# A change to a kernel

A Trainium2 kernel in raw Bass. Each change is traced through the code before it is run; then its result is given, and at the end why.

## The inputs

From the reference program:

~~~python
D_MODEL = 1024
BATCH = 1
SEQ = 512
DEPTH = 1
NORM_EPS = 1e-6
N_MOD = 6
RW_HEADS = 8
RW_HEAD_DIM = 64
RW_WIDTH = RW_HEADS * RW_HEAD_DIM
RW_DECAY_LORA = 64
RW_AAA_LORA = 64
RW_GATE_LORA = 128
RW_GN_EPS = 64e-5
RW_COLS = 3 * RW_WIDTH + RW_DECAY_LORA + RW_AAA_LORA + RW_GATE_LORA
NSA_HEADS = 8
NSA_KV_GROUPS = 2
NSA_HPG = NSA_HEADS // NSA_KV_GROUPS
NSA_HEAD_DIM = 64
NSA_WIDTH = NSA_HEADS * NSA_HEAD_DIM
NSA_KV_WIDTH = NSA_KV_GROUPS * NSA_HEAD_DIM
NSA_N_BRANCH = 3
NSA_COLS = NSA_WIDTH + 6 * NSA_KV_WIDTH + NSA_N_BRANCH * NSA_HEADS
CMP_LEN = 32
CMP_STRIDE = 16
CMP_RATIO = CMP_LEN // CMP_STRIDE
CMP_HIDDEN = 256
SEL_BLK = 64
SEL_RATIO = SEL_BLK // CMP_STRIDE
SEL_TOPN = 16
WINDOW = 512
Q_BLK = 128
ROPE_THETA = 10000.0
MASK_NEG = -1e30
SEL_FORCE = 1e9
N_BRANCHES = 2
MERGE_COLS = N_BRANCHES * D_MODEL
IN_COLS = RW_COLS + NSA_COLS + MERGE_COLS
N_EXPERT_GROUPS = 4
EXPERTS_PER_GROUP = 8
N_EXPERTS = N_EXPERT_GROUPS * EXPERTS_PER_GROUP
~~~

The reference program's inputs, by name, type and shape:

~~~text
x: float32 [1, 512, 1024]
c: float32 [1, 1024]
w_ada: float32 [1, 1024, 6144]
b_ada: float32 [1, 6144]
norm_mix_g: float32 [1, 1024]
w_in: float32 [1, 1024, 5144]
rwkv_mu: float32 [1, 1792]
rwkv_w0: float32 [1, 512]
rwkv_w2: float32 [1, 64, 512]
rwkv_a0: float32 [1, 512]
rwkv_a2: float32 [1, 64, 512]
rwkv_g2: float32 [1, 128, 512]
rwkv_kk: float32 [1, 512]
rwkv_ka: float32 [1, 512]
rwkv_rk: float32 [1, 8, 64]
rwkv_ln_w: float32 [1, 512]
rwkv_ln_b: float32 [1, 512]
cmp_pe_k: float32 [1, 32, 64]
cmp_w1_k: float32 [1, 2048, 256]
cmp_w2_k: float32 [1, 256, 64]
cmp_pe_v: float32 [1, 32, 64]
cmp_w1_v: float32 [1, 2048, 256]
cmp_w2_v: float32 [1, 256, 64]
p_rwkv: float32 [1, 512, 1024]
p_nsa: float32 [1, 512, 1024]
w_out: float32 [1, 1024, 1024]
norm_ffn_g: float32 [1, 1024]
w_router_grp: float32 [1, 1024, 4]
b_router_grp: float32 [1, 4]
w_router_exp: float32 [1, 1024, 32]
b_router_exp: float32 [1, 32]
moe_w_gate: float32 [1, 32, 1024, 512]
moe_w_up: float32 [1, 32, 1024, 512]
moe_w_down: float32 [1, 32, 512, 1024]
norm_final_g: float32 [1024]
~~~

## The kernel

This version passes the check below. Parts that the changes do not touch are left out, as marked.

~~~python
from contextlib import ExitStack
import numpy as np
import concourse.bass as bass
from concourse import mybir
P = 128
D = 1024
T = 512
NT = T // P
KD = D // P
RW = 512
HEADS = 8
HD = 64
CT = RW // P
RW_COLS = 3 * RW + 64 + 64 + 128
ZT_TILES = RW_COLS // P
NSA0 = RW_COLS
GATE0 = NSA0 + 512 + 6 * 128 + 24
IN_COLS = GATE0 + 2 * D
NCMP = 31
E = 32
EG = 8
NG = 4
EH = 512
HALF = P // 2
NPAIR = E // 2
OVER = 2 * T // HALF - 1
NBLK = NPAIR + OVER
R = 9
R2 = 6
RP = 3
FRONT = 5
SLOT = 4096
NEG = -1e30
F32 = mybir.dt.float32
BF16 = mybir.dt.bfloat16
I32 = mybir.dt.int32
U32 = mybir.dt.uint32
ALU = mybir.AluOpType
ACT = mybir.ActivationFunctionType
AX = mybir.AxisListType.X
def constants():
    f = np.float32
    i = np.arange(P)
    parts = {}
# ... lines 45 to 50 stand in the diff
        same = (i[:, None] % HD // (2 * m)) == (half_of[None, :] // (2 * m))
        parts[f"lvl{n}"] = same & (i[:, None] % (2 * m) < m) & (half_of[None, :] % (2 * m) >= m)
    parts["lvlid"] = i[:, None] % HD == half_of[None, :]
    head_of = np.arange(RW) // HD
    parts["headsums"] = (head_of.reshape(CT, P).T[:, :, None] == np.arange(HEADS)).reshape(P, CT * HEADS)
# ... lines 56 to 62 stand in the diff
    ang = (np.arange(T, dtype=f)[:, None] * inv[None, :]).astype(f)
    cos, sin = np.cos(ang).astype(f), np.sin(ang).astype(f)
    tile = lambda a: a.reshape(NT, P, -1).transpose(1, 0, 2).reshape(P, -1)
    parts["cos"], parts["sin"] = tile(cos), tile(sin)
    end = np.arange(NCMP) * 16 + 31
    parts["ccos"] = np.tile(cos[end].T, (4, 1)) * f(0.5)
    parts["csin"] = np.concatenate([-sin[end].T, sin[end].T] * 2) * f(0.5)
    seen = np.concatenate([end, [T]])[None, :] <= np.arange(T)[:, None]
    parts["cmask"] = tile(np.where(seen, 0.0, NEG))
    parts["cseen"] = tile(seen.any(1, keepdims=True).astype(f))
    parts["expert"] = np.broadcast_to(np.arange(E), (P, E))
    parts["expert_down"] = np.broadcast_to(E - np.arange(E), (P, E))
    parts["group_down"] = np.broadcast_to(NG - np.arange(NG), (P, NG))
    parts["group_down_of"] = np.broadcast_to(NG - np.arange(E) // EG, (P, E))
    parts["iota"] = np.broadcast_to(i, (P, P))
    parts["place"] = i[:, None]
    parts["steps"] = np.broadcast_to(HALF * np.arange(1, T // HALF), (P, T // HALF - 1))
    parts["tile_down"] = np.broadcast_to(NT - np.tile(np.arange(NT), 2), (P, 2 * NT))
    parts["entry_down"] = np.broadcast_to(2 * NT - np.arange(2 * NT), (P, 2 * NT))
    late = lambda k: 2 if k == "headspread" else 1 if k.startswith("lvl") else 0
    at, cols, n, common = {}, [], 0, 0
    for k in sorted(parts, key=late):
        at[k] = (n, n + parts[k].shape[1])
        n += parts[k].shape[1]
        common = common if late(k) else n
        cols.append(parts[k].astype(f))
    return np.concatenate(cols, 1), at, common
def stream_units(A):
    ada = A["w_ada"][0].rearrange("(p k) n -> p k n", k=KD)
    win = A["w_in"][0].rearrange("(p k) n -> p k n", k=KD)
    units = []
    def ada_unit(u):
        units.append((f"ada{u}", [(0, P, (KD, 512), ada[:, :, 512 * u:512 * u + 512])]))
    def win_unit(name, c0, n):
        units.append((name, [(0, P, (KD, n), win[:, :, c0:c0 + n])]))
    def rows_unit(name, u, c0):
        units.append((f"{name}{u}", [(0, P, (1, D), ada[:, 4 * u + h:4 * u + h + 1, c0:c0 + D]) for h in range(4)]))
    for u in range(2):
        rows_unit("sc", u, D)
    units.append(("zr0", [(0, P, (4, 512), win[:, 4 * h:4 * h + 4, 0:512]) for h in range(2)]))
    for u in range(2):
        rows_unit("sh", u, 0)
# ... lines 105 to 130 left out
def build(nc, A, out):
    consts_np, at, NC = constants()
    units = stream_units(A)
    index = {name: n for n, (name, _) in enumerate(units)}
    NU = len(units)
    where = [0, 2, 1, 0, 2] + [n % RP for n in range(FRONT, NU - 2)] + [RP, RP + 1]
    total, arrived, fills, turn_of = [0] * R, [], [0] * R, []
    for n, (_, parts) in enumerate(units):
        total[where[n]] += 16 * len(parts) if n >= FRONT else 0
        arrived.append(total[where[n]])
        turn_of.append(fills[where[n]])
        fills[where[n]] += 1
    fills[R2 - 1] += 1
    fills[0] += 1
    with ExitStack() as top:
        stage_sems = []
        def sem(name):
            stage_sems.append(nc.alloc_semaphore(name))
            return stage_sems[-1]
        def end_stage():
            nc.clear_and_free_semaphores(stage_sems)
            nc.all_engine_barrier()
            stage_sems.clear()
        def alloc(ctx, name, shape, dt=F32):
            return ctx.enter_context(nc.sbuf_tensor(name, shape, dt))
        def sb(name, shape, dt=F32):
            return alloc(top, name, shape, dt)
        ring = sb("ring", [P, RP, SLOT])
        more = []
        cst = sb("cst", [P, NC])
        ones_bf = sb("ones_bf", [P, P], BF16)
        strict_bf = sb("strict_bf", [P, P], BF16)
        mod = sb("mod", [P, 6, D])
        mcol = sb("mcol", [P, 2, KD])
        ps = top.enter_context(nc.psum_tensor("ps", [P, 8, 512], F32))
        gates_dram = nc.dram_tensor("gates_dram", [2, T, D], F32).ap()
        mod_dram = nc.dram_tensor("mod_dram", [1, 2, D], F32).ap()
        u2_dram = nc.dram_tensor("u2_dram", [T, D], F32).ap()
        y_dram = nc.dram_tensor("y_dram", [2 * T, D], F32).ap()
        def C(name):
            a, b = at[name]
# ... lines 172 to 178 stand in the diff
        def slot(name, k, n):
            return ring_slot(where[index[name]])[:, 0:k * n].rearrange("p (k n) -> p k n", k=k)
        def need(eng, name):
            n = index[name]
            eng.wait_ge(unit_in[where[n]], arrived[n])
        def give_back(eng, name):
            eng.sem_inc(unit_free[where[index[name]]], 1)
        def load_units(eng, first, last):
            for n in range(first, last):
                if turn_of[n]:
                    eng.wait_ge(unit_free[where[n]], turn_of[n])
                at_ = 0
                for m, (p0, np_, (k, w), src) in enumerate(units[n][1]):
                    landed = s_part[n][m] if n < FRONT else unit_in[where[n]]
                    eng.dma_start(ring_slot(where[n])[p0:p0 + np_, at_:at_ + k * w].rearrange("p (k n) -> p k n", k=k), src)\
                       .then_inc(landed, 16)
                    if n < FRONT:
                        at_ += k * w
        def warm(pe, n=8):
            for _ in range(n):
                pe.matmul(ps[:, 7, :], C("ident"), cst[:, 0:T], start=True, stop=True)
        class Chain:
            def __init__(self, eng, s):
                self.eng, self.s, self.n = eng, s, 0
            def __call__(self, ins):
                self.n += 1
                ins.then_inc(self.s, 1)
                self.eng.wait_ge(self.s, self.n)
        mixers = top.enter_context(ExitStack())
        zrT = alloc(mixers, "zrT", [P, ZT_TILES, T])
        par = alloc(mixers, "par", [P, 34])
        rwkv = top.enter_context(ExitStack())
        vt = alloc(rwkv, "vt", [P, NT, RW])
        bt = alloc(rwkv, "bt", [P, CT, T])
        bonus = alloc(rwkv, "bonus", [P, NT, HEADS])
        carry = alloc(rwkv, "carry", [P, CT, NT - 1])
        NL = at["headspread"][0] - NC
        late = alloc(rwkv, "late", [P, NL])
        attn = top.enter_context(ExitStack())
        x = zrT[:, 0:8, :].rearrange("p (i a) n -> p i (a n)", a=2)
        kcvc = alloc(attn, "kcvc", [P, 2, T])
# ... lines 220 to 266 left out
        DK = -float(np.exp(-0.5))
        def chunks(ap):
            return ap.rearrange("p (c t) -> p c t", c=NT)
        s_c, s_h, s_small = sem("s_c"), sem("s_h"), sem("s_small")
        s_csig, s_dve, s_bf, s_par, s_parT = sem("s_csig"), sem("s_dve"), sem("s_bf"), sem("s_par"), sem("s_parT")
        s_acc, s_modp, s_mod, s_zp, s_ze, s_zbz, s_shift = (sem(f"s_{x}") for x in
            "acc modp mod zp ze zbz shift".split())
        c_ld, c_pe, c_kc, c_blk, c_g1, c_th, c_h, c_kT, c_dve, c_v0 = (
            sem(f"c_{n}") for n in "ld pe kc blk g1 th h kT dve v0".split())
        c_fill = sem("c_fill")
        s_gd = [sem(f"s_gd{n}") for n in range(2)]
        (w_ld, w_th, w_kk, w_sq, w_ss, w_lp, w_e, w_rk, w_use, w_b, w_A, w_rn, w_pool, w_job,
         w_jobA, w_jobD) = (
            sem(f"w_{n}") for n in "ld th kk sq ss lp e rk use b A rn pool job jobA jobD".split())
        junk1 = ps[:, 6:8, :].rearrange("p b n -> p (b n)")
        s_bz, s_bias = sem("s_bz"), sem("s_bias")
        s_ak, s_pk, s_csil = sem("s_ak"), sem("s_pk"), sem("s_csil")
        acc1 = early[:, 0:2 * D]
        warm_root = alloc(stage1, "warm_root", [P, 1])
        first_shift = alloc(stage1, "first_shift", [P, 4])
        s_u3, s_wa, s_wz, s_rb = (sem(f"s_{n}") for n in "u3 wa wz rb".split())
        x_sq, x_ms, x_rt, x_rs, x_sc, x_T, x_ev, s_u1 = (sem(f"x_{n}") for n in "sq ms rt rs sc T ev u1".split())
        xss, xms, xrt, xrs = (n1s[:, n, :] for n in range(4))
        ztiles = [("T", f"zr{t // 4}", t, P * (t % 4)) for t in range(ZT_TILES)]
        ztiles += [("q", "q", i, 0) for i in range(NT)]
        ztiles += [("T", "kcvc", ZT_TILES + t, P * t) for t in range(2)]
        ztiles += [("kv", "kv", i, 0) for i in range(NT)]
        ztiles += [("gl", None, 0, 0)]
        zg0 = len(ztiles)
        ztiles += [("zg", f"zg{b}{j}", i, 0) for j in range(2) for b in range(2) for i in range(NT)]
        ztiles.insert(zg0 + 1, ("gs", None, 0, 0))
        zg_of = {n: m for m, n in enumerate(n for n, t in enumerate(ztiles) if t[0] == "zg")}
        last_of = {u: n for n, (_, u, _, _) in enumerate(ztiles) if u}
        ada_at, u, now = [], 4, 0
        for _, name, _, _ in ztiles:
            ada_at.append([])
            now = index[name] if name else now
            while u < 12 and index[f"ada{u}"] < now + RP - 1:
                ada_at[-1].append(u)
                u += 1
        ada_at = [[]] + ada_at[:-1]
        ada_later = [[], []] + ada_at[:-2]
        jobs = [(9, "H", 0), (11, "S", 0), (12, "S", 1), (13, "S", 2), (14, "S", 3), (14, "V", 0), (15, "V", 1),
                (16, "V", 2), (16, "V", 3), (17, "W", 0), (17, "A", 0), (19, "W", 1), (19, "A", 1), (20, "B", 0),
                (21, "W", 2), (21, "A", 2), (23, "B", 1), (24, "P", 0), (25, "W", 3), (25, "A", 3), (27, "B", 2), (28, "B", 3),
                (36, "K", 0), (37, "X", 0), (38, "C", 0), (39, "K", 1), (40, "X", 1), (41, "C", 1)]
        job_at = {(kind, c): k for k, (_, kind, c) in enumerate(jobs)}
        by_act = [sum(kind in "HVWAK" for _, kind, _ in jobs[:k + 1]) for k in range(len(jobs))]
        by_dve = [sum(kind in "SBPXC" for _, kind, _ in jobs[:k + 1]) for k in range(len(jobs))]
        def jobs_after(n, kinds):
            return [(k, kind, c) for k, (at_, kind, c) in enumerate(jobs) if at_ == n and kind in kinds]
        def side(k):
            return ps[:, 6 + k % 2, :]
        scan_at, outs_at, exp_at = ({a: c for c, a in enumerate(t)} for t in
                                    ((18, 20, 22, 26), (19, 21, 23, 27), (18, 20, 22, 26)))
        with nc.Block() as block:
            @block.sync
# ... lines 324 to 331 stand in the diff
                for parity in range(2):
                    for g in range(2):
                        sp.dma_start(kc2[HD * parity:HD * parity + HD, :, g, 0:T - parity],
                                     kcvc[HD * g:HD * g + HD, :, parity:T]).then_inc(c_kc, 16)
                load_units(sp, index["w1k"], index["w1v"] + 1)
                for n in range(2):
                    sp.wait_ge(s_gd[n], 16 * 8)
            @block.gpsimd
            def _(pool):
                link = Chain(pool, w_pool)
                pool.dma_start(gcol[:, :], A["norm_mix_g"][0].rearrange("(p k) -> p k", k=KD)).then_inc(s_small, 16)
                pool.dma_start(bcol[:, :, :], A["b_ada"][0, 0:2 * D].rearrange("(s p k) -> p s k", s=2, k=KD))\
                    .then_inc(s_small, 16)
                pool.dma_start(wgl[:, :, :], A["w_in"][0].rearrange("(p k) n -> p k n", k=KD)
                               [:, :, NSA0 + 1280:NSA0 + 1312]).then_inc(s_small, 16)
                pool.memset(mod[:, 2:6, :], 0.0).then_inc(s_bz, 1)
                row = 0
                for name in ("rwkv_mu", "rwkv_w0", "rwkv_a0", "rwkv_kk", "rwkv_ka"):
                    v = A[name].rearrange("a (t p) -> (a t) p", p=P)
                    pool.dma_start(parr[row:row + v.shape[0], :], v).then_inc(s_par, 16)
                    row += v.shape[0]
                pool.dma_start(parr[row:row + CT, :], A["rwkv_rk"][0].rearrange("(t h) d -> t (h d)", h=2))\
                    .then_inc(s_par, 16)
# ... lines 355 to 363 stand in the diff
                pool.dma_start(lora[0:HD, :], A["rwkv_w2"][0]).then_inc(w_ld, 16)
                pool.dma_start(lora[HD:P, :], A["rwkv_a2"][0]).then_inc(w_ld, 16)
                for n, name in enumerate(("k", "v")):
                    pool.dma_start(pe_rows[:, n, :], A[f"cmp_pe_{name}"][0].rearrange("(l q) d -> l (q d)", q=2))\
                        .then_inc(c_ld, 16)
                    pool.dma_start(w2[:, 2 * n, :, :], A[f"cmp_w2_{name}"][0].rearrange("(t f) d -> f t d", t=2))\
                        .then_inc(c_ld, 16)
                for n in range(2):
                    pool.dma_start(w2[:, 1, :, 32 * n:32 * n + 32],
                                   A["cmp_w2_k"][0].rearrange("(t f) d -> f t d", t=2)[:, :, 32 - 32 * n:64 - 32 * n])\
                        .then_inc(c_ld, 16)
                pool.memset(vrep[:, :], 0.0).then_inc(c_v0, 1)
                pool.memset(kcT[:, :], 0.0).then_inc(c_v0, 1)
                pool.memset(zb[:, :, 0:1], 0.0).then_inc(s_zbz, 1)
                pool.wait_ge(s_small, 48)
                pool.wait_ge(s_par, 96)
                pool.wait_ge(w_ld, 64)
                pool.wait_ge(c_v0, 2)
                pool.dma_start(y_dram.rearrange("(p b) (a d) -> p (b a) d", p=P, a=2),
                               vrep[:, :].unsqueeze(1).to_broadcast([P, 4 * T // P, 512])).then_inc(c_fill, 16)
                for c in range(CT):
                    pool.wait_ge(w_jobD, by_dve[job_at["S", c]])
                    pool.wait_ge(w_jobA, by_act[job_at["A", c]])
                    pool.wait_ge(w_rk, c + 1)
                    link(pool.tensor_tensor(av[:, :], kkn[:, c, :], av[:, :], ALU.mult))
# ... lines 389 to 394 stand in the diff
                        k = kv[:, i, 256 * b:256 * b + 128].rearrange("p (h d) -> p h d", d=32)
                        kh = kv[:, i, 256 * b:256 * b + 128].rearrange("p (g c d) -> p g c d", c=2, d=32)
                        t, s_ = (rope_k[:, x_, :].rearrange("p (h d) -> p h d", d=32) for x_ in range(2))
                        th, sh = (rope_k[:, x_, :].rearrange("p (g c d) -> p g c d", c=2, d=32) for x_ in range(2))
                        cos = C("cos")[:, 32 * i:32 * i + 32].unsqueeze(1).to_broadcast([P, 4, 32])
                        sin = C("sin")[:, 32 * i:32 * i + 32].unsqueeze(1).to_broadcast([P, 4, 32])
                        link(pool.tensor_tensor(t, k, cos, ALU.mult))
                        link(pool.tensor_tensor(s_, k, sin, ALU.mult))
                        link(pool.tensor_tensor(kh[:, :, 0, :], th[:, :, 0, :], sh[:, :, 1, :], ALU.subtract))
                        link(pool.tensor_tensor(kh[:, :, 1, :], th[:, :, 1, :], sh[:, :, 0, :], ALU.add))
                pool.wait_ge(w_b, CT)
                pool.wait_ge(c_kc, 64)
                pool.wait_ge(c_pe, 1)
                for n in range(2):
                    link(pool.memset(blk[n][:, :, :, NCMP:], 0.0))
                    for half in range(2):
                        for g in range(2):
                            src = kc2[:, n, g, :].rearrange("p (m r x) -> p r m x", r=8, x=2)
                            link(pool.tensor_tensor(blk[n][:, 8 * half:8 * half + 8, g, 0:NCMP],
                                                    src[:, :, half:half + NCMP, 0],
                                                    peT[:, n, 8 * half:8 * half + 8].unsqueeze(2)
                                                    .to_broadcast([P, 8, NCMP]), ALU.add))
                    pool.sem_inc(c_blk, 1)
                pool.wait_ge(c_ld, 96)
            @block.scalar
            def _(act):
                act.wait_ge(s_c, 16)
                act.activation(csig[:, :], crow[:, :], ACT.Sigmoid).then_inc(s_csig, 1)
                act.wait_ge(s_csig, 1)
                act.activation(warm_root[:, :], csig[:, 0:1], ACT.Sqrt)
                def root(i):
                    act.wait_ge(x_ms, i + 1)
                    act.activation(xrt[:, i:i + 1], xms[:, i:i + 1], ACT.Sqrt).then_inc(x_rt, 1)
                act.wait_ge(s_h, 16)
                for i in range(NT):
                    if i:
                        act.wait_ge(x_sq, i)
                    act.activation(junk1, x[:, i, :], ACT.Square, accum_out=xss[:, i:i + 1]).then_inc(x_sq, 1)
                    if i:
                        root(i - 1)
                root(NT - 1)
                act.wait_ge(s_const, 16)
# ... lines 437 to 444 left out
                for n, (kind, _, i, _) in enumerate(ztiles):
# ... lines 446 to 509 left out
                    for _, _, c in jobs_after(n, "X"):
                        act.wait_ge(c_g1, c + 1)
                        act.activation(h2, h1, ACT.Tanh, scale=float(np.sqrt(2 / np.pi))).then_inc(c_th, 1)
                    if n in exp_at:
                        c = exp_at[n]
                        ee, ei = ees[c % 2], eis[c % 2]
                        act.wait_ge(w_lp, c + 1)
                        if c >= 2:
                            act.wait_ge(w_use, c - 1)
                            act.wait_ge(w_b, c - 1)
                        act.activation(ee[:, :], logp[:, :], ACT.Exp, scale=DK).then_inc(w_e, 1)
                        lp = chunks(logp[:, :])
                        act.activation(chunks(ei[:, :]), lp[:, :, 1:], ACT.Exp, scale=-DK).then_inc(w_e, 1)
                        act.activation(e0s[:, c % 2, :], lp[:, :, 0], ACT.Exp, scale=-DK).then_inc(w_e, 1)
                    for u in ada_later[n]:
                        act.wait_ge(s_modp, u + 1)
                        act.activation(mod[:, u // 2, 512 * (u % 2):512 * (u % 2) + 512], ps[:, 4 + u % 2, :],
                                       ACT.Copy).then_inc(s_mod, 1)
            @block.vector
            def _(dve):
                link = Chain(dve, s_dve)
                dve.wait_ge(s_csig, 1)
                link(dve.tensor_tensor(csil[:, :], crow[:, :], csig[:, :], ALU.mult))
                dve.sem_inc(s_csil, 1)
                def ada(u):
                    need(dve, f"ada{u}")
                    w = slot(f"ada{u}", KD, 512)
                    a = acc[:, u % 2, :]
                    if u >= 2:
                        dve.wait_ge(s_modp, u - 1)
                    if u == 4:
                        dve.wait_ge(s_bias, 16)
                    link(dve.scalar_tensor_tensor(a, w[:, 0, :], csil[:, 0:1],
                                                  mod[:, u // 2, 512 * (u % 2):512 * (u % 2) + 512], ALU.mult, ALU.add))
                    for k in range(1, KD):
                        link(dve.scalar_tensor_tensor(a, w[:, k, :], csil[:, k:k + 1], a, ALU.mult, ALU.add))
                    give_back(dve, f"ada{u}")
                    dve.sem_inc(s_acc, 1)
                def piece(name, k):
                    dve.wait_ge(s_part[index[f"{name}{k // 4}"]][k % 4], 16)
                    return slot(f"{name}{k // 4}", 4, D)[:, k % 4, :]
                def x_root(i):
                    dve.wait_ge(x_sq, i + 1)
# ... lines 553 to 558 stand in the diff
                        dve.tensor_scalar(a, w, csil[:, k:k + 1], None, ALU.mult).then_inc(s_ak, 1)
                    else:
                        dve.wait_ge(s_ak, k // 2)
                        dve.scalar_tensor_tensor(a, w, csil[:, k:k + 1], a, ALU.mult, ALU.add).then_inc(s_ak, 1)
                x_root(0)
                x_root(1)
                scale_row(1)
                x_root(2)
                x_root(3)
                for k in (3, 5, 7):
                    scale_row(k)
                dve.wait_ge(s_ak, KD // 2)
                dve.wait_ge(s_const, 16)
                dve.tensor_copy(ones_bf[:, :], C("ones")).then_inc(s_bf, 1)
                dve.tensor_copy(strict_bf[:, :], C("strict")).then_inc(s_bf, 1)
                def columns(s_):
                    dve.wait_ge(s_modp, 4 - 2 * s_)
                    link(dve.tensor_tensor(scol[:, s_, :], ps[:, 4, KD * s_:KD * s_ + KD], bcol[:, s_, :], ALU.add))
                dve.wait_ge(s_small, 48)
                columns(1)
                link(dve.scalar_tensor_tensor(scol[:, 1, :], scol[:, 1, :], 1.0, gcol[:, :], ALU.add, ALU.mult))
                dve.sem_inc(s_mod, 4)
                dve.wait_ge(x_ev, 2 * NT)
                for k in range(KD):
                    dve.tensor_scalar(uT[:, k, :], uT[:, k, :], scol[:, 1, k:k + 1], None, ALU.mult).then_inc(s_u1, 1)
                for k in range(KD):
                    w, a = piece("sh", k), acc1[:, 0:D]
                    if k == 0:
                        link(dve.tensor_scalar(a, w, csil[:, 0:1], None, ALU.mult))
                    else:
                        link(dve.scalar_tensor_tensor(a, w, csil[:, k:k + 1], a, ALU.mult, ALU.add))
                    if k % 4 == 3:
# ... lines 591 to 596 stand in the diff
                link(dve.tensor_scalar(a, w[:, 0, :], scol[:, 0, 0:1], None, ALU.mult))
                for k in range(1, KD):
                    link(dve.scalar_tensor_tensor(a, w[:, k, :], scol[:, 0, k:k + 1], a, ALU.mult, ALU.add))
                dve.sem_inc(s_wa, 1)
                dve.wait_ge(s_wz, 1)
                dve.tensor_copy(first_shift[:, :], ps[:, 5, 0:4]).then_inc(s_rb, 1)
                for k in range(KD):
                    if k < KD - 1:
                        dve.wait_ge(s_u3, k + 1)
                    else:
                        dve.wait_ge(s_zp, 4)
                    dve.tensor_scalar(uT[:, k, :], uT[:, k, :], scol[:, 0, k:k + 1], None, ALU.add).then_inc(s_u1, 1)
                dve.wait_ge(s_mod, 5)
                link(dve.tensor_scalar(omka[:, :], par[:, 26:30], -1.0, 1.0, ALU.mult, ALU.add))
                def scan_and_key(c):
                    dve.wait_ge(w_jobA, by_act[job_at["W", c]])
                    for i in range(NT):
                        link(dve.tensor_tensor_scan(wtab[:, P * i:P * i + P], C("ones"),
                                                    sg[:, c % 2, P * i:P * i + P], 0.0, ALU.mult, ALU.add))
                    cum, lp = chunks(wtab[:, :]), chunks(logp[:, :])
                    mid = cum[:, :, P // 2 - 1:P // 2]
                    if c:
                        dve.wait_ge(w_e, 3 * c)
                    link(dve.tensor_tensor(lp[:, :, 1:], cum, mid.to_broadcast([P, NT, P]), ALU.subtract))
                    link(dve.tensor_scalar(lp[:, :, 0:1], mid, -1.0, None, ALU.mult))
                    dve.sem_inc(w_lp, 1)
                    dve.wait_ge(w_jobA, by_act[job_at["A", c]])
                    t0, t1 = zd[:, 0:T], tmp[:, c % 2, :]
                    link(dve.tensor_scalar(t0, av[:, :], par[:, 26 + c:27 + c], omka[:, c:c + 1], ALU.mult, ALU.add))
                    link(dve.tensor_tensor(kT_[:, c, :], kT_[:, c, :], t0, ALU.mult))
                    if c >= 2:
                        dve.wait_ge(w_job, job_at["B", c - 2] + 1)
                    dve.scalar_tensor_tensor(t1, rT[:, c, :], par[:, 30 + c:31 + c], kT_[:, c, :], ALU.mult, ALU.mult)\
                        .then_inc(w_rk, 1)
                    dve.wait_ge(w_rk, c + 1)
                def outs(c):
                    dve.wait_ge(w_e, 3 * (c + 1))
                    dve.wait_ge(w_jobD, by_dve[job_at["S", c]])
                    e3 = chunks(ees[c % 2][:, :])
                    dve.wait_ge(w_jobA, by_act[job_at["V", c]])
                    dve.scalar_tensor_tensor(chunks(vT[:, c, :]), chunks(kkn[:, c, :]), -1.0, e3[:, :, 0:P],
                                             ALU.mult, ALU.mult).then_inc(w_A, 1)
# ... lines 639 to 725 left out
            def _(pe):
                pe.wait_ge(s_const, 16)
                def spread_mod(u):
                    pe.wait_ge(s_acc, u + 1)
                    pe.wait_ge(s_mod, max(u, 5))
                    pe.matmul(ps[:, 4 + u % 2, :], C("ones"), acc[:, u % 2, :], start=True, stop=True).then_inc(s_modp, 1)
                def column(s_, h, k, lhs, rhs, first, last):
                    return pe.matmul(ps[HD * h:HD * h + HD, 4, KD * s_ + k:KD * s_ + k + 1], lhs, rhs, start=first, stop=last)
                def column_row(r):
                    pe.wait_ge(s_part[index[f"sc{r // 4}"]][r % 4], 16)
                    w = slot(f"sc{r // 4}", 4, D)[:, r % 4, :]
                    for k in range(KD):
                        for h in range(2):
                            ins = column(1, h, k, w[:, 512 * h + k:512 * h + 512:KD], csil[:, r:r + 1], r == 0 and k == 0, False)
                    ins.then_inc(s_pk, 1)
# ... lines 741 to 744 left out
                def column_sums(s_):
# ... lines 746 to 749 left out
                    for k in range(KD):
                        for h in range(2):
                            ins = column(s_, h, k, acc1[:, D * s_ + 512 * h + k:D * s_ + 512 * h + 512:KD],
                                         C("ones")[:, 0:1], s_ == 0 and k == 0, k == KD - 1)
                    ins.then_inc(s_modp, 2)
                def first_sums():
                    pe.wait_ge(s_wa, 1)
                    for t in range(4):
                        ins = pe.matmul(ps[:, 5, t:t + 1], acc[:, 1, P * t:P * t + P], C("ones")[:, 0:1], start=True, stop=True)
                    ins.then_inc(s_wz, 1)
                def x_turned(i):
                    pe.wait_ge(x_sc, i + 1)
# ... lines 762 to 769 left out
                stacked = late[:, at["lvlid"][0] - NC:at["lvlid"][1] - NC]
# ... lines 771 to 787 left out
                    elif kind == "P":
                        pe.wait_ge(c_ld, 96)
                        for n_ in range(2):
                            ins = pe.transpose(side(k)[:, 16 * n_:16 * n_ + 16], pe_rows[:, n_, :], C("ident")[0:16, 0:16])
                    elif kind == "K":
                        w1 = "w1" + "kv"[c]
                        need(pe, w1)
                        pe.wait_ge(c_blk, c + 1)
                        for l in range(16):
                            r = slice(HD * (l % 2), HD * (l % 2) + HD)
                            ins = pe.matmul(side(k)[r, 0:256], blk[c][:, l, :, :].rearrange("p g n -> p (g n)"),
                                            slot(w1, 16, 256)[:, l, :], start=(l < 2), stop=(l >= 14))
                    elif kind == "X":
                        pe.wait_ge(w_jobA, by_act[job_at["K", c]])
                        for t in range(2):
                            ins = pe.matmul(side(k)[:, HD * t:HD * t + HD], hp[:, c, P * t:P * t + P], stacked,
                                            start=True, stop=True)
                    elif kind == "C" and c == 0:
                        pe.wait_ge(c_h, 1)
                        for r in range(2):
                            for t in range(2):
                                for g in range(2):
                                    ins = pe.matmul(side(k)[HD * g:HD * g + HD, 32 * r:32 * r + NCMP], w2[:, r, t, :],
                                                    hidk[:, t, g, 0:NCMP], start=(t == 0), stop=(t == 1))
                    elif kind == "C":
                        pe.wait_ge(c_h, 3)
                        for g in range(2):
                            for t in range(2):
                                ins = pe.matmul(side(k)[:, HD * g:HD * g + HD],
                                                hidv[:, t, g, :, :].rearrange("p j n -> p (j n)"), w2[:, 2, t, :],
                                                start=(t == 0), stop=(t == 1))
                    else:
                        pe.wait_ge(w_rk, c + 1)
                        for i in range(NT):
                            ins = pe.matmul(side(k)[:, 2 * i:2 * i + 2], tmp[:, c % 2, P * i:P * i + P], C("headsel"),
                                            start=True, stop=True)
                    ins.then_inc(w_job, 1)
                for _ in range(2):
                    pe.matmul(ps[:, 5, :], C("ident"), cst[:, 0:T], start=True, stop=True)
                pe.wait_ge(s_csil, 1)
                column_row(0)
                x_turned(0)
# ... lines 830 to 837 stand in the diff
                pe.transpose(ps[:, 6, 0:34], parr[:, :], C("ident")[0:34, 0:34]).then_inc(s_parT, 1)
                column_row(6)
                column_sums(1)
                scales_back(1)
# ... lines 842 to 847 stand in the diff
                    if n >= 4:
                        pe.wait_ge(s_ze, n - 3)
                    if kind == "gs":
                        pe.wait_ge(s_ze, zg0)
                        for t in range(NT):
                            ins = pe.matmul(ps[:, n % 4, P * t:P * t + 32], gst[:, 1, P * t:P * t + P], C("stack32"),
                                            start=True, stop=True)
                    if n == 2:
                        column_sums(0)
                    elif n == 3:
                        first_sums()
                    for k in range(KD if kind != "gs" else 0):
                        if n == 0:
                            pe.wait_ge(s_u1, k + 1)
                            if k % 4 == 0:
                                pe.wait_ge(s_part[index["zr0"]][k // 4], 16)
                        elif n == 4:
                            pe.wait_ge(s_u1, KD + k + 1)
                        if kind == "T":
                            w = 256 if name in ("zr3", "kcvc") else 512
                            ins = pe.matmul(ps[:, n % 4, :], slot(name, KD, w)[:, k, c0:c0 + P], uT[:, k, :],
                                            start=(k == 0), stop=(k == KD - 1))
                            if n == 3 and k < KD - 1:
                                ins.then_inc(s_u3, 1)
                        elif kind == "gl":
                            ins = pe.matmul(ps[32 * (k % 4):32 * (k % 4) + 32, n % 4, :], wgl[:, k, :], uT[:, k, :],
                                            start=(k < 4), stop=(k >= 4))
                        else:
                            w = slot(name, KD, 512)[:, k, :]
                            if kind == "q":
                                w = w.rearrange("p (g j d) -> p j g d", g=2, j=4)
                            ins = pe.matmul(ps[:, n % 4, :], uT[:, k, P * i:P * i + P], w, start=(k == 0), stop=(k == KD - 1))
                    ins.then_inc(s_zp, 1)
                    if name and last_of[name] == n:
                        pe.wait_ge(s_zp, n + 1)
                        give_back(pe, name)
                    for u in ada_later[n]:
                        spread_mod(u)
                    if 6 <= n < 6 + CT:
                        c = n - 6
                        pe.wait_ge(w_sq, c + 1)
# ... lines 889 to 916 left out
        (a_bf, a_qT, a_q, a_kT, a_k, a_sc, a_dve, a_cad, a_csub, a_cex, a_cp, a_cT, a_cTe, a_S, a_mx, a_ex, a_rc, a_scl, a_TR,
         a_evD, a_evA, a_PV, a_o, a_oe) = (
            sem(f"a_{n}") for n in ("bf qT q kT k sc dve cad csub cex cp cT cTe S mx ex rc scl TR "
                                    "evD evA PV o oe").split())
        a_col = sem("a_col")
# ... lines 922 to 927 left out
        with nc.Block() as block:
            @block.sync
            def _(sp):
                load_units(sp, index["w1v"] + 1, index["wo0"])
# ... lines 932 to 1118 left out
        def L8(name):
            a_, b_ = at[name]
            return late[:, a_ - NC:b_ - NC]
# ... lines 1122 to 1130 left out
        q_ld, q_yc, q_sq, q_v, q_s, q_yb, q_done = (sem(f"q_{n}") for n in "ld yc sq v s yb done".split())
# ... lines 1132 to 1185 left out
        g_gr, g_ge, g_ldA, g_ldP, g_xf0, g_xt0, g_x0, g_x0e, g_lm, g_t1, g_t1e, g_x, g_xe, g_xt, g_xte = (
            sem(f"g_{n}") for n in "gr ge ldA ldP xf0 xt0 x0 x0e lm t1 t1e x xe xt xte".split())
        g_ng, g_ne = sem("g_ng"), sem("g_ne")
        g_t2, g_t2e, g_x2, g_x2e = (sem(f"g_{n}") for n in "t2 t2e x2 x2e".split())
        g_kb, g_kbe, g_w, g_we, g_u, g_ue, g_y, g_ye, g_s, g_se, g_dve, g_pool = (
            sem(f"g_{n}") for n in "kb kbe w we u ue y ye s se dve pool".split())
# ... lines 1192 to 1215 left out
        with nc.Block() as block:
# ... lines 1217 to 1254 left out
            def _(dve):
                link = Chain(dve, g_dve)
                a_ = at["incl"][0]
                mask = cst[:, a_:a_ + 2 * P].unsqueeze(1).to_broadcast([P, 2, 2 * P])
# ... lines 1259 to 1542 left out
        q_g, q_fin, q_dve, q_pool = (sem(f"q_{n}") for n in "g fin dve pool".split())
# ... lines 1544 to 1603 left out
        (m_yT, m_yTe, m_p, m_mg, m_mT, m_mTe, m_o, m_h, m_dve, m_h0, m_g, m_wr, m_lg, m_bias, m_wg) = (
            sem(f"m_{n}") for n in "yT yTe p mg mT mTe o h dve h0 g wr lg bias wg".split())
        m_gt = [sem(f"m_gt{n}") for n in range(2)]
        n2s = alloc(top, "n2s", [P, 4, NT])
        xss2, xms2, xrt2, xrs2 = (n2s[:, n, :] for n in range(4))
        n2_sq, n2_ms, n2_rt, n2_rs, n2_u, n2_row, n2_T, n2_ev = (sem(f"n2_{n}") for n in "sq ms rt rs u row T ev".split())
        scratch = uT[:, :, :].rearrange("p k t -> p (k t)")
        used = [0]
        def rb(name, shape, dt=F32):
            n = int(np.prod(shape[1:]))
# ... lines 1614 to 1646 left out
        r_a, r_b, r_e, r_oh, r_rk, r_dve, r_at, r_tab, r_sl, r_ov, r_row = (
            sem(f"r_{n}") for n in "a b e oh rk dve at tab sl ov row".split())
# ... lines 1649 to 1653 left out
        x_in = [sem(f"x_in{q_}") for q_ in range(2)]
        y_st = [sem(f"y_st{q_}") for q_ in range(2)]
        e_xT, e_xe, e_g, e_sl, e_u, e_hd, e_hT, e_he, e_d, e_y = (
            sem(f"e_{n}") for n in "xT xe g sl u hd hT he d y".split())
        v_ld, v_idx, v_x, v_xT, v_xe, v_g, v_sl, v_hd, v_hT, v_he, v_d, v_y, v_seen = (
            sem(f"v_{n}") for n in "ld idx x xT xe g sl hd hT he d y seen".split())
# ... lines 1660 to 1662 left out
        x_clear, r_ya, r_ent, r_wp, r_wt = (sem(n) for n in ("x_clear", "r_ya", "r_ent", "r_wp", "r_wt"))
        e_mat, e_diag, e_wat, e_dve, f_c = (sem(n) for n in ("e_mat", "e_diag", "e_wat", "e_dve", "f_c"))
        late_units = (("d", NPAIR - 2), ("u", NPAIR - 1), ("d", NPAIR - 1))
        rest = {(kind, b): [sem(f"rest_{kind}{b}_{n}") for n in range(2)] for kind, b in late_units}
        v_tok, v_wt, v_m1, v_m2, v_m, v_cm, v_c = (sem(f"v_{n}") for n in "tok wt m1 m2 m cm c".split())
        y_rows = y_dram.rearrange("(j i p) d -> i j p d", j=2, p=P)
        def place_of(kind, b, half):
            if b == 0 and kind != "d":
                pos = 2 * "gu".index(kind)
            elif kind == "d":
                pos = 4 + 6 * b + (2 if b < NPAIR - 1 else 0)
            else:
                pos = 4 + 6 * (b - 1) + 4 * "gu".index(kind)
# ... lines 1676 to 1683 left out
        def load_expert(eng, kind, b):
            for half in range(2):
# ... lines 1686 to 1696 left out
                src = dn[e_] if kind == "d" else gu["gu".index(kind)][e_]
# ... lines 1698 to 1729 left out
        f_in = [sem(f"f_in{n}") for n in range(2 * NT)]
        f_ld, f_warm, f_eps, f_h, f_sq, f_rt, f_o, f_out, f_dve = (sem(f"f_{n}") for n in "ld warm eps h sq rt o out dve".split())
        out_t = out[0].rearrange("(i p) d -> i p d", p=P)
        with nc.Block() as block:
            @block.sync
            def _(sp):
# ... lines 1736 to 1740 left out
                load_units(sp, index["wo0"], index["wo1"])
                sp.wait_ge(m_mg, 2)
                gate(2)
                load_units(sp, index["wo1"], NU)
# ... lines 1745 to 1910 left out
            def _(dve):
# ... lines 1912 to 1997 left out
                link(dve.tensor_tensor_scan(ovi[:, :], C("ones")[:, 0:E], nov[:, :], 0.0, ALU.mult, ALU.add))
# ... lines 1999 to 2150 left out
            def _(pe):
# ... lines 2152 to 2262 left out
                def product(kind, b):
# ... lines 2264 to 2269 left out
                    for k in range(KD):
# ... lines 2271 to 2273 left out
                        for r in range(2):
                            ins = pe.matmul(ps[HALF * r:HALF * r + HALF, "gu".index(kind), :],
# ... lines 2276 to 2372 left out
def kernel(**inputs):
# ... lines 2374 to 2379 left out
    for name in _INS:
        a = _np.ascontiguousarray(inputs[name])
        arrays[f"in_{name}_dram"] = a
        aps[name] = nc.dram_tensor(f"in_{name}_dram", a.shape, _mybir.dt.from_np(a.dtype), kind="ExternalInput").ap()
    table = constants()[0]
    arrays["consts_dram"] = table
    aps["consts"] = nc.dram_tensor("consts_dram", table.shape, _mybir.dt.float32, kind="ExternalInput").ap()
# ... lines 2387 to 2390 left out
~~~

## The check

Each version is built for the chip and then run in the instruction-level simulator with its race detector on. The run must end, and the outputs must be finite and agree with the reference within bounds. A version can fail by a data race, a semaphore race, a deadlock, NaN or inf, wrong values, a read of memory that it has not written, or a refusal by the build. The simulator fills memory that was never written with NaN and refuses most reads of bytes that still belong to an earlier tile.

## Change 1, to the kernel above

~~~diff
--- before.py
+++ after.py
@@ -45,6 +45,7 @@
     parts["ident"] = np.eye(P)
     parts["incl"] = (i[:, None] <= i[None, :])
     parts["strict"] = (i[:, None] < i[None, :])
+    parts["ones"] = np.ones((P, P))
     half_of = np.arange(HD)
     for n in range(6):
         m = 1 << n
@@ -56,7 +57,6 @@
     parts["headspread"] = (i[:, None] == head_of[None, :])
     parts["headsel"] = (i[:, None] // HD == np.arange(2)[None, :])
     parts["causal"] = np.where(i[None, :] <= i[:, None], 0.0, NEG)
-    parts["ones"] = np.ones((P, P))
     parts["stack32"] = i[:, None] % 32 == np.arange(32)[None, :]
     half = HD // 2
     inv = np.exp(f(-np.log(10000.0)) * np.arange(half, dtype=f) / f(half)).astype(f)
@@ -172,7 +172,7 @@
             return cst[:, a:b]
         unit_in = [nc.alloc_semaphore(f"unit_in{s}") for s in range(R)]
         unit_free = [nc.alloc_semaphore(f"unit_free{s}") for s in range(R)]
-        s_const = sem("s_const")
+        s_const, s_const2 = sem("s_const"), sem("s_const2")
         s_part = [[sem(f"s_part{n}_{m}") for m in range(len(units[n][1]))] for n in range(FRONT)]
         def ring_slot(s_):
             return ring[:, s_, :] if s_ < RP else more[0][:, s_ - RP, :] if s_ < R2 else more[s_ - R2 + 1]
@@ -324,8 +324,10 @@
             def _(sp):
                 sp.dma_start(crow[:, :], A["c"][0].rearrange("(p k) -> p k", k=KD)).then_inc(s_c, 16)
                 sp.dma_start(x, A["x"][0].rearrange("(i p) d -> p i d", p=P)).then_inc(s_h, 16)
-                sp.dma_start(cst[:, :], A["consts"][:, 0:NC]).then_inc(s_const, 16)
-                load_units(sp, 0, index["w1k"])
+                sp.dma_start(cst[:, 0:T], A["consts"][:, 0:T]).then_inc(s_const, 16)
+                load_units(sp, 0, index["zr0"])
+                sp.dma_start(cst[:, T:], A["consts"][:, T:NC]).then_inc(s_const2, 16)
+                load_units(sp, index["zr0"], index["w1k"])
                 sp.wait_ge(w_use, CT)
                 sp.wait_ge(w_b, CT)
                 sp.wait_ge(s_ze, 20)
@@ -355,9 +357,6 @@
                 pool.wait_ge(s_bz, 1)
                 pool.dma_start(mod[0:1, 2:6, :], A["b_ada"][:, 2 * D:6 * D].rearrange("a (s n) -> a s n", s=4))\
                     .then_inc(s_bias, 16)
-                for i in range(NT):
-                    pool.wait_ge(x_rs, i + 1)
-                    pool.tensor_scalar(x[:, i, :], x[:, i, :], xrs[:, i:i + 1], None, ALU.mult).then_inc(x_sc, 1)
                 pool.wait_ge(x_ev, 2 * NT)
                 pool.dma_start(late[:, :], A["consts"][:, NC:NC + NL]).then_inc(w_ld, 16)
                 pool.dma_start(spread[:, :], A["consts"][0:HEADS, NC + NL:NC + NL + RW]).then_inc(w_ld, 16)
@@ -389,6 +388,7 @@
                     pool.wait_ge(w_e, 3 * (c + 1))
                     pool.wait_ge(w_A, c + 1)
                     pool.tensor_tensor(bt[:, c, :], av[:, :], eis[c % 2][:, :], ALU.mult).then_inc(w_b, 1)
+                pool.wait_ge(s_const2, 16)
                 for i in range(NT):
                     pool.wait_ge(s_ze, 21 + i)
                     for b in range(2):
@@ -553,6 +553,8 @@
                     dve.tensor_scalar(xms[:, i:i + 1], xss[:, i:i + 1], 1.0 / D, 1e-6, ALU.mult, ALU.add).then_inc(x_ms, 1)
                     dve.wait_ge(x_rt, i + 1)
                     dve.reciprocal(xrs[:, i:i + 1], xrt[:, i:i + 1]).then_inc(x_rs, 1)
+                    dve.wait_ge(x_rs, i + 1)
+                    dve.tensor_scalar(x[:, i, :], x[:, i, :], xrs[:, i:i + 1], None, ALU.mult).then_inc(x_sc, 1)
                 def scale_row(k):
                     w, a = piece("sc", k), acc1[:, D:2 * D]
                     if k == 1:
@@ -591,6 +593,7 @@
                         give_back(dve, f"sh{k // 4}")
                 dve.sem_inc(s_acc, 4)
                 columns(0)
+                dve.wait_ge(s_const2, 16)
                 for m in range(2):
                     dve.wait_ge(s_part[index["zr0"]][m], 16)
                 w, a = slot("zr0", KD, 512), acc[:, 1, :]
@@ -830,8 +833,8 @@
                 column_row(2)
                 x_turned(1)
                 scales_back(0)
+                column_row(4)
                 x_turned(2)
-                column_row(4)
                 x_turned(3)
                 pe.wait_ge(s_par, 96)
                 pe.wait_ge(x_sq, NT)
@@ -842,6 +845,7 @@
                 pe.wait_ge(x_ev, 2 * NT)
                 pe.wait_ge(s_small, 48)
                 pe.wait_ge(s_mod, 5)
+                pe.wait_ge(s_const2, 16)
                 for n, (kind, name, i, c0) in enumerate(ztiles):
                     if name and name != "zr0":
                         need(pe, name)
~~~

### Trace

1. The diff, in order.
   - `parts["ones"]` moves to directly after `strict`. This changes column offsets in `cst` only.
   - The semaphore `s_const2` is added.
   - SP splits the constant load into `cst[:, 0:T]` on `s_const` and `cst[:, T:]` on `s_const2`. The second part is issued after sc0 and sc1 and before zr0.
   - Pool loses the loop that scales `x` on waits of `x_rs`.
   - Pool gains a wait on `s_const2` before rope.
   - DVE's `x_root` gains the wait on `x_rs` and the scaling of `x[:, i, :]` with `x_sc`.
   - DVE gains a wait on `s_const2` after `columns(0)`.
   - PE swaps `column_row(4)` and `x_turned(2)`, and waits on `s_const2` before the ztiles loop.

2. Layout of the constants. `sorted` is stable and `late` gives 0 to ident, incl, strict and ones. They come first in insertion order: ident 0:128, incl 128:256, strict 256:384, ones 384:512. T is 512, so the first DMA covers exactly these four tables. `lvl*` has key 1, including `lvlid`, and `headspread` has key 2, so moving `ones` leaves NC and NL alone. The host table comes from the same `constants()`, so offsets and data agree. One printed reader spans two tables: `cst[:, a_:a_ + 2 * P]` from `at["incl"][0]`, which needs strict right after incl. It still is, at 128:384. The `late` load from column NC and the `spread` load from NC + NL are unaffected.

3. The two DMAs. The destination `cst[:, T:]` has NC - 512 columns and so does the source `A["consts"][:, T:NC]`. NC is above 512, since headsums, headsel, causal and the cos tables follow. The byte ranges are disjoint, so PE reading `cst[:, 0:T]` while the second part lands touches none of its bytes. Each DMA has its own semaphore, so the Trainium skill's warning in "DMA: Bandwidth & Descriptors" about two DMAs in flight sharing one semaphore does not arise.

4. Does the split of `load_units` alter slots or waits? Units are sc0, sc1, zr0, sh0, sh1, and `where` begins 0, 2, 1, 0, 2. `load_units(sp, 0, 2)` loads sc0 and sc1 with turn 0, without a wait. The second call starts at n=2: zr0 has turn 0, sh0 waits for `unit_free[0]` at 1, and sh1 for `unit_free[2]` at 1. All loop state is per unit (`at_` restarts at 0). The second constant DMA is issued before the first blocking wait, so `s_const2` reaches 16 without help from any engine.

5. Which reads occur under only `s_const`? PE: the two matmuls into bank 5 read ident and `cst[:, 0:T]`; `transpose(..., parr)` reads ident; `column_sums(1)` reads `C("ones")[:, 0:1]`. All end at or before column 512. DVE: `ones_bf` and `strict_bf` copy from 384:512 and 256:384. `columns(1)`, the scaling of `uT` and the sh rows read no constant table. The bodies of `x_turned` and `scales_back`, and ACT's first lines after `s_const`, are left out; no printed line there names another table.

6. Reads of the second part. PE's `stack32` and `headsel` lie in or after the ztiles loop, behind its wait for 16. Pool's `C("cos")` and `C("sin")` come right after its new wait. The `av`/`kkn` products before that use no constants. DVE's scans read `C("ones")`, in the first part; anything later on DVE sits behind its own wait. ACT has no new wait, but its work on ztiles follows `s_zp` increments made by PE after PE's wait on `s_const2`, which orders the DMA before it. These reads are covered.

7. The `x` scaling on DVE, i=0. ACT waits `s_h`, then Square reads `x[:, 0, :]` and gives `x_sq` 1. DVE waits `x_sq` ≥ 1, writes xms, ACT `root(0)` gives `x_rt` 1, and DVE's reciprocal gives `x_rs` 1. Is the reciprocal read stale by the next DVE instruction as its pointer scalar? The skill page "VectorE: DVE Perf Modes" says the pipeline drain does not protect such a read and that a semaphore does. `dve.wait_ge(x_rs, i + 1)` stands between, so the value is visible. The in-place write follows ACT's read through `x_sq`, and follows the load DMA through `s_h` and ACT. At i=3, `x_rs` is 4 and `x_sc` ends at 4, the same counts PE's `x_turned(i)` waits for. The operands are fp32 in SBUF, from partition 0, with a [P, 1] scalar: legal on DVE.

8. Can the move close a cycle? DVE's `x_root(0)` needs ACT's `root(0)`, issued after Square(1), which needs only `x_sq` 1. `root(3)` follows Square(3). None of these ACT steps needs `x_sc` or a PE result. `scale_row(1)` needs a piece of sc0. PE's `column_row(0)` needs `s_csil`, given before. The chain moves forward only.

9. What left with the Pool block? Its four waits on `x_rs`. Pool next waits `x_ev` ≥ 8 before loading `late`, and `x_ev` follows the transposes, which follow `x_sc` from DVE, which follows `x_rs`. The remaining wait implies the removed ones. Pool's earlier DMAs and memset never depended on them. Later DVE writes into `zrT`, part of which is `x`, follow PE's reads through `s_zp` and then ACT's `s_ze`, hence DVE's scaling writes too.

10. The PE swap. `column_row(4)` waits `s_part` of sc1 piece 0, an unconditional load. It writes bank 4 with start false, since only r=0, k=0 starts. The clearing write stays first, and `column_row(2)`, 4 and 6 keep their order, so `s_pk` values at `scales_back(0)` and `scales_back(1)` remain 2 and 4. x_turned(2) still precedes x_turned(3). The bank of `x_turned` is unprinted, but it already ran between `column_row(2)` and `column_row(4)`, so a bank-4 bit clear there would be no newer hazard; `x_turned(1)` still runs between them.

11. Semaphore bookkeeping. `s_const2` is made with `sem`, so `end_stage` clears it; PE, DVE and Pool all waited for its full 16 before the block ends. The first stage's printed names, with the 18 unit semaphores, come to about 99, below the 256 on the core, of which some are reserved. `x_sc` and `x_rs` each have one incrementing engine, DVE.

12. Weighing. No fault was followed to an end. The riskiest new access is DVE's scaling of `x` by the just-written `xrs` column, closed by `dve.wait_ge(x_rs, i + 1)`. Next are reads past column 512, closed by the three waits on `s_const2`. What is left is a table read in an unprinted early line. The forecast is that the version passes.

Verdict before the run: it passes the check (chance of passing: 93 in 100).

### Result

The version passed the check. It also gave the right result on a Trainium2 chip.

## Why change 1 passed

A near version failed with a semaphore race:

~~~text
SemaphoreRace: PE (I-1155) waits for semaphore $118 s_const >= 16, which can be met by SP (I-54) (incremented it to 16) and also by SP (I-63) (incremented it to 32): on hardware the wait may pass after either.
~~~

From that version to this one:

~~~diff
--- before.py
+++ after.py
@@ -173,5 +173,5 @@
         unit_in = [nc.alloc_semaphore(f"unit_in{s}") for s in range(R)]
         unit_free = [nc.alloc_semaphore(f"unit_free{s}") for s in range(R)]
-        s_const = sem("s_const")
+        s_const, s_const2 = sem("s_const"), sem("s_const2")
         s_part = [[sem(f"s_part{n}_{m}") for m in range(len(units[n][1]))] for n in range(FRONT)]
         def ring_slot(s_):
@@ -327,5 +327,5 @@
                 sp.dma_start(cst[:, 0:T], A["consts"][:, 0:T]).then_inc(s_const, 16)
                 load_units(sp, 0, index["zr0"])
-                sp.dma_start(cst[:, T:], A["consts"][:, T:NC]).then_inc(s_const, 16)
+                sp.dma_start(cst[:, T:], A["consts"][:, T:NC]).then_inc(s_const2, 16)
                 load_units(sp, index["zr0"], index["w1k"])
                 sp.wait_ge(w_use, CT)
@@ -389,5 +389,5 @@
                     pool.wait_ge(w_A, c + 1)
                     pool.tensor_tensor(bt[:, c, :], av[:, :], eis[c % 2][:, :], ALU.mult).then_inc(w_b, 1)
-                pool.wait_ge(s_const, 32)
+                pool.wait_ge(s_const2, 16)
                 for i in range(NT):
                     pool.wait_ge(s_ze, 21 + i)
@@ -594,5 +594,5 @@
                 dve.sem_inc(s_acc, 4)
                 columns(0)
-                dve.wait_ge(s_const, 32)
+                dve.wait_ge(s_const2, 16)
                 for m in range(2):
                     dve.wait_ge(s_part[index["zr0"]][m], 16)
@@ -846,5 +846,5 @@
                 pe.wait_ge(s_small, 48)
                 pe.wait_ge(s_mod, 5)
-                pe.wait_ge(s_const, 32)
+                pe.wait_ge(s_const2, 16)
                 for n, (kind, name, i, c0) in enumerate(ztiles):
                     if name and name != "zr0":
~~~

The place most easily broken is the split constant load. SP issues `cst[:, 0:T]`, then sc0 and sc1, then `cst[:, T:]`, with no wait between the two constant DMAs, so both can be in flight. The near version put both on `s_const`, with early waits for 16 and later ones for 32. Its message says that PE (I-1155), waiting for `s_const >= 16`, can be met by SP (I-54), which brings it to 16, and also by SP (I-63), which brings it to 32. These are the two constant loads: no other line of SP's block increments `s_const`.

The Trainium skill's page "DMA: Bandwidth & Descriptors" gives the chip's reason: each SDMA engine adds its share when its own data lands, and DMAs are not ordered across engines. Increments of the second load can therefore fill the count while part of the first is missing, and PE could read a stale `ident`. That corruption on a chip is not run.

Here `.then_inc(s_const2, 16)` takes the second load off `s_const`. Each semaphore has one DMA, and its 16 means that this DMA has landed. PE, DVE and Pool each wait `s_const2` at 16 before their printed reads past column 512. The deciding rule is in the message and the skill page.

The trace in hindsight. Step 3 decided it: each DMA has its own semaphore, which is exactly what the near version lacked. Step 4 adds that SP meets no blocking wait before the second constant load; this excludes a hang there and also shows that both loads can be in flight. The recounts agree: four tables of 128 columns make 512, `x_ev` waits for 8, and the first stage's 81 names plus 18 unit semaphores make 99.



Steps 5, 6, 9 and 10 rest partly on left-out lines: the bodies of `x_turned` and `scales_back`, ACT's reads in the ztiles loop, and what increments `x_ev`. The passes in the simulator and on the chip leave no failure from them in the runs made. No second fault was named.

To carry over. When one DMA load is split in two with no wait between the parts, check that each part has its own semaphore if any wait counts only one of them, and that every read of the later part follows a wait that counts that part's full 16.
